# A change to a kernel

A Trainium2 kernel in raw Bass. Each change is traced through the code before it is run; then its result is given, and at the end why.

## The inputs

From the reference program:

~~~python
D_MODEL = 1024
BATCH = 1
SEQ = 512
DEPTH = 1
DEC_BATCH = 8
DEC_SEQ = 1
PAST_LEN = 2048
PAGE_SIZE = 128
HEAD_DIM = 64
D_MIX = D_MODEL
GROUP_W = D_MIX // 4
C_CONV = GROUP_W
H_NSA = GROUP_W // HEAD_DIM
H_MOBA = GROUP_W // HEAD_DIM
C_POOL = GROUP_W
CONV_W = 31
L_CMP = 32
CMP_STRIDE = 16
L_SEL = 64
N_SEL = 16
WINDOW = 512
MOBA_BLOCK = 256
MOBA_TOPK = 3
POOL_WINDOWS = (2, 4, 8, 16)
POOL_GROUPS = len(POOL_WINDOWS)
POOL_GW = C_POOL // POOL_GROUPS
POOL_MAX = max(POOL_WINDOWS)
D_FF = 4 * D_MODEL
ALPHA = (2 * DEPTH) ** 0.25
BETA = (8 * DEPTH) ** -0.25
LN_EPS = 1e-5
Q_CHUNK = 64
WIN_QBLOCK = 128
ATTN_SCALE = HEAD_DIM ** -0.5
N_CONV_IN = 2 * C_CONV
N_NSA_Q = H_NSA * HEAD_DIM
N_NSA_KV = 6 * HEAD_DIM
N_NSA_G = 3 * H_NSA
N_MOBA_IN = 3 * H_MOBA * HEAD_DIM
N_POOL_IN = C_POOL
N_IN = N_CONV_IN + N_NSA_Q + N_NSA_KV + N_NSA_G + N_MOBA_IN + N_POOL_IN
IN_SPLITS = tuple(int(s) for s in np.cumsum([N_CONV_IN, N_NSA_Q, N_NSA_KV, N_NSA_G, N_MOBA_IN]))
~~~

The reference program's inputs, by name, type and shape:

~~~text
x_prompt: float32 [1, 512, 1024]
x_sample: float32 [8, 1, 1024]
cache_moba_kv: float32 [1, 160, 128, 2, 4, 64]
cache_nsa_kv: float32 [1, 160, 128, 4, 64]
state_nsa_win: float32 [1, 8, 512, 2, 64]
state_conv: float32 [1, 8, 30, 256]
state_pool: float32 [1, 8, 15, 256]
page_table: int32 [8, 16]
w_in: float32 [1, 1024, 2188]
conv_dw: float32 [1, 31, 256]
conv_dw_b: float32 [1, 256]
conv_ln_g: float32 [1, 256]
conv_ln_b: float32 [1, 256]
conv_pw: float32 [1, 256, 256]
nsa_cmp_pos: float32 [1, 2, 32, 64]
nsa_cmp_w1: float32 [1, 2, 2048, 64]
nsa_cmp_w2: float32 [1, 2, 64, 64]
pool_w: float32 [1, 4, 64, 64]
pool_scale: float32 [1, 256]
w_out: float32 [1, 1024, 1024]
ln1_g: float32 [1, 1024]
ln1_b: float32 [1, 1024]
w_up: float32 [1, 1024, 4096]
w_down: float32 [1, 4096, 1024]
ln2_g: float32 [1, 1024]
ln2_b: float32 [1, 1024]
~~~

## The kernel

This version passes the check below. Parts that the changes do not touch are left out, as marked.

~~~python
import concourse.bass as bass
from concourse import mybir
from contextlib import ExitStack
import numpy as np
F32 = mybir.dt.float32
F32R = mybir.dt.float32r
BF16 = mybir.dt.bfloat16
I32 = mybir.dt.int32
ALU = mybir.AluOpType
ACT = mybir.ActivationFunctionType
AX = mybir.AxisListType
P = 128
D = 1024
KT = D // P
T, B = 512, 8
NT = T + B
HALF = NT // 2
NX = NT + 2
H, HD = 4, 64
PAGE, PAGES = 128, 16
NPOOL = 160
NCHUNK = 128
NCMP = NCHUNK - 1
NCMP_P = T // 16 - 1
NSELB = 33
CW = 31
ALPHA = 2.0 ** 0.25
EPS = 1e-5
NEG = -1e30
FF = 4 * D
NG = 4
QT = T // P
S_CMP, S_Q, S_KSEL, S_KWIN, S_V, S_GATE, S_CA, S_CG, S_PO, S_MQ, S_MK, S_MV = 0, 1, 3, 4, 5, 6, 7, 9, 11, 13, 15, 17
NSLOT = 19
PANEL_SLOT = [S_CA, S_CG, S_CMP, S_Q, S_Q + 1, S_CA + 1, S_CG + 1, S_PO, S_PO + 1, S_MQ, S_MQ + 1,
              S_KSEL, S_V, S_MK, S_MK + 1, S_MV, S_MV + 1]
NSA_PANEL = 5
N_IN_PANELS = len(PANEL_SLOT)
NGATE, GW = 12, 32
ROW_SLOTS = [(S_GATE, S_KSEL, S_V, S_KWIN), (S_Q, S_Q + 1, S_MQ, S_MQ + 1), (S_MK, S_MK + 1, S_MV, S_MV + 1)]
MIX_SLOT = [S_CA, S_CA + 1, S_Q, S_Q + 1, S_MQ, S_MQ + 1, S_PO, S_PO + 1]
MIX_ORDER = [0, 1, 6, 7, 2, 3, 4, 5]
OUT0 = N_IN_PANELS
FFN = []
# ... lines 45 to 47 left out
N_PANELS = FF0 + len(FFN)
LAST = N_PANELS - KT
AHEAD = [(LAST - 6,), (LAST - 5,), (LAST - 4,), (LAST - 3,), (LAST - 2,), (LAST - 1, LAST, LAST + 1), (LAST + 2, LAST + 3), (LAST + 4, LAST + 5)]
UPS_END = FF0 + max(_q for _q, _f in enumerate(FFN) if _f[0] == "up") + 1
NRAW, NW = 3, 2
NCONSTS = 7
C_ID, C_COVER, C_DELTA, C_HM, C_INVC, C_INVW, C_PICK, C_GSUM, C_HM4 = 0, 128, 161, 169, 173, 205, 207, 223, 235
NCONST = 239
M_ID, M_ROW, M_COL, M_CMP = 0, HD, HD + 2 * P, HD + 4 * P
NMASK = (M_CMP + T) // 2
V_DW, V_DWB, V_CG, V_CB, V_PS, V_G1, V_B1, V_G2, V_B2, V_POS, V_W2, V_PW, V_PO = (
    0, 62, 64, 66, 68, 70, 78, 86, 94, 102, 134, 198, 710)
NVEC = 966
ROWS = [r for _i in range(QT) for r in [("cmp", 0, _i)] + [(_k, _t, _i) for _k in ("sel", "win") for _t in range(2)]]
NR0 = len(ROWS)
ROWS += [("moba", _t, _i) for _i in reversed(range(QT)) for _t in range(2)]
NR = len(ROWS)
COLS = [c for _t in range(2) for c in [("cmp", _t, 0)] + [(_k, _t, _j) for _k in ("sel", "win") for _j in range(QT)]]
COLS += [("moba", _t, _j) for _t in range(2) for _j in range(QT)]
NC = len(COLS)
OUTS_OF = [("nsa", 0), ("nsa", 1), ("moba", 0), ("moba", 1)]
BRANCH = {"cmp": 0, "sel": 1, "win": 2, "moba": 3}
def out_of(n):
    kind, t, j = COLS[n]
    return OUTS_OF.index(("moba" if kind == "moba" else "nsa", t))
COL_FIRST = [n == 0 or out_of(n) != out_of(n - 1) for n in range(NC)]
COL_LAST = [n == NC - 1 or out_of(n) != out_of(n + 1) for n in range(NC)]
MU = B * 4
MB = MU // 2
def col_banks(n):
    return (0, 3) if COLS[n][0] == "moba" and n % 2 else (4, 5)
ATT_PANEL = 13
ROW_PIECES = (4, 9, 9, 6)
MB1, PAIR_T = 10, 10.5
SELV_POOL = (1, 3, 5)
NCN = sum(c[0] != "moba" for c in COLS)
ALONE = CW
TAPS = [(k, 0) for k in range(ALONE)]
for _q in range(CW):
    TAPS += [(ALONE + _q, 0)] * (ALONE + _q < CW) + [(_q, 1)]
TAPS_BEHIND = {1: 6, 2: 6, 3: 6, 4: 6, 5: 7, 6: 8, 7: 8, 8: 8, 9: 7}
PIECES = 4
def timeline():
# ... lines 91 to 93 left out
    def panel(i, mid=()):
        out = []
        ahead = 2 if i >= OUT0 else 1
        if i >= LAST - KT:
            for m in AHEAD[i - LAST + KT]:
                out += [("split", m)] + ([("load_panel", m + 2)] if m + 2 < N_PANELS else [])
            return out + [("mm", i)] + list(mid) + [("evac", i)]
        if i + ahead < N_PANELS and i + ahead != OUT0:
            out.append(("split", i + ahead))
        if i + NRAW + ahead - 1 < N_PANELS and (i >= OUT0 or i + NRAW < OUT0):
            out.append(("load_panel", i + NRAW + ahead - 1))
        out.append(("mm", i))
        out += list(mid)
        out.append(("evac", i))
        return out
    def spread(atoms, extras):
        out = []
        n = len(atoms)
        for q, s in enumerate(atoms):
            out.append(s)
            out += [e for e in extras[q * len(extras) // n:(q + 1) * len(extras) // n] if e]
        return out
    def pieces(i, first, n, extras):
        out = [s for s in panel(i) if s[0] not in ("mm", "evac")]
        atoms = [s for q in range(n) for s in (("mm", i, q, n), ("row", first + q))]
        if i == ATT_PANEL:
            r = [s for s in atoms if s[0] == "row"]
            m = [("mm", i, q, KT) for q in range(KT)]
            return (out + m[:1] + [("kv", B)] + m[1:3] + [("csc", 0)] + m[3:4] + [("zcols", 0)] + m[4:6] + r[:1] + m[6:7] + r[1:2] + m[7:8]
                    + [("evac", i)] + extras + r[2:])
        if i == N_IN_PANELS - 1:
            atoms = [s for q in range(n) for s in (("mm", i, q, n + 2), ("row", first + q))]
            return out + spread(atoms, extras) + [("lse", 0), ("lse", 1)] + [("mm", i, q, n + 2) for q in (n, n + 1)] + [("evac", i)]
        return out + spread(atoms[:-1] + [("evac", i), atoms[-1]], extras)
    def merged(*streams):
        steps = [s for stream in streams for s in stream]
        return [s for _, s in sorted(steps, key=lambda p: p[0])]
    taps = 0
    pending = []
    att = 0
    M = lambda lo, hi: [s for g in range(lo, hi) for s in (("mu", g), None, ("mt", g), None, ("mp", g), None)]
    extras = {13: [("ctr", 0), ("zrow", 0)],
              14: [("cimp", 0), ("win", 0), None, None, None, ("winsum", 0), None, None] + M(0, 3),
              15: M(3, 4) + [("topk", 0)] + M(4, 5) + [("zrow", 1)] + M(5, 7),
              16: M(7, MB1)}
    for i in range(N_IN_PANELS):
        b = i - NSA_PANEL
        if i >= ATT_PANEL:
            tl += pieces(i, att, ROW_PIECES[i - ATT_PANEL], extras[i])
            att += ROW_PIECES[i - ATT_PANEL]
        else:
            step = panel(i, pending)
            if i == 0:
                at_ = step.index(("mm", 0))
                step[at_:at_ + 1] = [("mm", 0, 0, PIECES), ("gate", 0)] + [("mm", 0, q, PIECES) for q in range(1, PIECES)]
            if i == 4:
                at_ = step.index(("mm", 4))
                step[at_:at_ + 1] = [("mm", 4, 0, 2), ("cmpp", 0), ("mm", 4, 1, 2)]
            tl += step
        pending = []
# ... lines 154 to 165 left out
        if i == NSA_PANEL:
            tl.append(("qn", 0))
        if i == ATT_PANEL - 1:
            tl.append(("pool", 1))
        if 0 <= b < B:
# ... lines 171 to 183 left out
        if i == 8:
            tl += [("out_early", 0), ("pdiff", 0)]
        if i == 10:
            tl += [("cmean", 0), ("pool", 0), ("pdiff", 1), ("qm", 0), ("out_conv", 0)]
        if i == 11:
            tl += [("cvar", 0)]
        if i == 12:
            tl += [("cpw", 0), ("load_lo", 0)]
    rows = []
    head = [(0, ("out_z", 0)), (0, ("prep", 0)), (0.3, ("zrow", 2)), (0.5, ("vrow", 0)), (0.6, ("vrow", 1)),
            (2.5, ("lset", 0)), (3.3, ("own", 0)), (7.7, ("own", 1)), (12.1, ("own", 2)), (3.4, ("msplit", 0)), (7.8, ("msplit", 1))]
    units = []
    for g in range(MB1, MB):
        at_ = 1 + PAIR_T * (g - MB1)
        units += [(at_, ("mu", g)), (at_ + 3, ("mt", g)), (at_ + 4.5, ("mp", g))]
        units += [(at_, ("selv", k)) for k in range(6 * (g - MB1), 6 * (g - MB1 + 1)) if k < 4 * B]
    end = 1 + PAIR_T * (MB - MB1)
    join = [(8 + 2 * k, ("stat", k)) for k in range(5)] + [(18.5, ("comba", 0)), (19.8, ("combe", 0)), (20.9, ("comba", 1)), (22.5, ("comba", 2)), (25.8, ("backa", 0))]
    for b in range(B):
        at_ = 29 + (end - 38) / B * b
        join += [(at_ - 3, ("psc", b))] + [(at_ + 2.5 * c, ("st", b, c)) for c in range(2)] + [(at_ + 6.5, ("spv", b))]
        if b < NRAW:
            join.append((at_ + 6, ("load_panel", OUT0 + b)))
    join += [(end, ("fino", 0)), (end, ("msplit", 2)), (end, ("msplit", 3)), (end + 1, ("load_x", 1)), (end + 1, ("split", OUT0)), (end + 20, ("split", OUT0 + 1)), (end + 20, ("load_panel", OUT0 + NRAW)), (end + 9, ("fina", 0)),
             (end + 13, ("msplit", 4)), (end + 13, ("msplit", 5))]
    cols = []
    for n in range(NC + 1):
        at_ = 5 + (end - 8) / NCN * n if n < NCN else end + 1 + 2.5 * (n - NCN)
        if n < NC:
            cols.append((at_, ("cq", n)))
        if n:
            cols.append((at_ + 1.2, ("cv", n - 1)))
            if COL_LAST[n - 1]:
                cols.append((at_ + 1.3, ("ao", out_of(n - 1))))
    last = [(end, ("statm", 0)), (end + 0.1, ("combm", 0)), (end + 6.5, ("combe", 1)), (end + 8, ("combm", 1)), (end + 9.5, ("combm", 2)), (end + 12, ("backm", 0)), (end + 15.5, ("mpv", 0)), (end + 19, ("finm", 0)),
            (end + 25, ("msplit", 6)), (end + 25, ("msplit", 7))]
    tl += merged(head, rows, units, join, cols, last)
    def tail(n, m):
        out = {1: [("xsum", n)]}.get(m, [])
        out = out + [("pre", n, k) for k in {2: (3, 4), 3: (5,), 4: (6, 7)}.get(m, ())]
        return out + [("xs", n, k) for k in {2: (0,), 3: (1, 2), 4: (3, 4), 5: (5,), 6: (6,), 7: (7,)}.get(m, ())]
    for i in range(OUT0, FF0):
        tl += panel(i, [("smean", 0)] if i == OUT0 + 2 else []) + tail(0, i - OUT0)
    for i in range(FF0, LAST):
        step = panel(i)
        if i == FF0:
            at_ = step.index(("evac", i))
            step[at_:at_] = [("ln", 0), ("lnv", 0)]
        tl += step
        if i - FF0 < KT:
# ... lines 234 to 236 left out
    tl += [("split", LAST + 6), ("split", LAST + 7)]
    behind = {KT: [("ln", 1)], KT + 1: [("lnv", 1), ("ysub", 0)]}
    behind |= {KT + 2 + q: [("y", 0, 2 * q), ("y", 0, 2 * q + 1)] for q in range(KT // 2)}
    for q in range(2 * KT):
        h, k = q // KT, q % KT
        tl += [("mmh", q)] + ([("smean", 1 + h)] if k == 2 else []) + [("evach", q)] + tail(1 + h, k) + behind.get(q, [])
    tl += [("ln", 2), ("lnv", 2)] + [("y", 1, k) for k in range(KT)]
    return tl
TL = timeline()
Y_POOL_SUB = (3, 4, 5, 6, 7)
Y_SUB, Y_MUL = [], []
# ... lines 248 to 250 left out
ACC = []
for _s in TL:
    if _s[0] == "mm" and (len(_s) == 2 or _s[2] == 0):
        ACC.append(("mm", _s[1]))
    if _s[0] == "mmh":
        ACC.append(_s)
    if _s[0] in ("pool", "cmean", "cvar") or _s == ("gate", 1):
        ACC.append(_s)
    if _s[0] == "cpw":
        ACC += [("cpw", 0), ("cpw", 1)]
NACC1 = ACC.index(("mm", OUT0))
NACC0 = ACC.index(("mm", ATT_PANEL))
NACCF = ACC.index(("mm", FF0))
PAIR = [1 if NACC0 <= n < NACC1 else (n + (n < NACC0)) % 2 if n < NACCF else (0, 1, 3)[(n - NACCF) % 3] for n in range(len(ACC))]
PAIR = [-1 if k[0] == "mmh" else p for k, p in zip(ACC, PAIR)]
ACC_NO = {k: n for n, k in enumerate(ACC)}
def split_no(n):
    return PIECES + n
def reader(key):
    kind, n = key
    if kind == "mm":
        return int(n >= OUT0)
    if kind == "mmh":
        return 1
    return {"pool": 0, "gate": 0, "cmean": 1, "cvar": 0, "cpw": 0}[kind]
def nread(key):
    r = reader(key)
    return sum(reader(k) == r for k in ACC[:ACC_NO[key] + 1])
USES = [[], [], [], []]
for _s in TL:
    _k, _n = _s[:2]
    _banks = {"csc": (0,), "ctr": (1,), "cimp": (0, 1), "win": (0, 1), "mp": (1,), "mt": (1,), "stat": (2,), "backa": (2,), "st": (2,), "fina": (2,),
              "statm": (0, 1, 2), "backm": (2,), "mpv": (1, 2), "finm": (1,)}.get(_k, ())
    if _k in ("zrow", "vrow"):
        _banks = (_n % 2,)
    if _k == "mu":
        _banks = (0,)
    if _k == "lset":
# ... lines 289 to 291 left out
def nth(bank, step):
    return USES[bank].index(step)
def build(nc, a, o):
    ctx = ExitStack()
    with ctx:
        def sem(name):
            return ctx.enter_context(nc.semaphore(name))
        at = [16512]
        def place(name, shape, dt=F32, offset=None):
            size = 4
            for s in shape[1:]:
                size *= s
            if offset is None:
                offset = at[0]
                at[0] += (size + 31) // 32 * 32
            return nc.alloc_sbuf_tensor_at(name, shape, dt, offset=offset)
# ... lines 308 to 320 left out
        at[0] = o_a + 16384
        nsa_ring = place("nsa_ring", [P, 2, PAGES, 192])
        o_m = at[0]
        moba_lo = place("moba_lo", [P, 2, 4, 512])
        winK = place("winK", [P, B, 256], F32, o_a)
        winV = place("winV", [P, B, 4, HD], F32, o_a + 8192)
        PT = place("PT", [P, 2, 2, T], F32, o_a + 16384)
        XR = place("XR", [P, QT, P], F32, o_a + 16384 + 4096)
        moba_hi = place("moba_hi", [P, 2, 4, 512], F32, o_a + 24576)
        moba_ring = [moba_lo[:, 0], moba_lo[:, 1], moba_hi[:, 0], moba_hi[:, 1]]
        selV = [place(f"selV{b}", [P, PAGES, HD], F32, o_raw + ((OUT0 + b) % NRAW if b < NRAW else b) * PAGES * HD * 4 if b < B - 1 else o_op + (KT + 6) * NT * 4) for b in range(B)]
        WB = place("WB", [B, 11, P], F32, o_op + 2 * NT * 4)
        hidH = [place(f"hidH{g}", [P, KT, NT], F32R, (o_z, o_op)[g]) for g in range(2)]
        hidL = [place(f"hidL{g}", [P, KT, NT], F32R, (o_z, o_op)[g] + KT * NT * 4) for g in range(2)]
        oxH = place("oxH", [P, KT, NX], F32R, o_z + 2 * KT * NT * 4)
        oxL = place("oxL", [P, KT, NX], F32R, o_z + 2 * KT * NT * 4 + KT * NX * 4)
        o_after_hid = o_z + 2 * KT * NT * 4 + 2 * KT * NX * 4
        relu = place("relu", [P, 2, NT], F32, o_after_hid)
        hsq = place("hsq", [P, 2, NT], F32, o_after_hid + 2 * NT * 4)
# ... lines 340 to 343 left out
        def last_sum(n, k):
            return ("mmh", (n - 1) * KT + k) if n else ("mm", OUT0 + k)
        def centred(eng, n, k):
            if k < 3:
                eng.wait_ge(ln_d, 3 * n + k + 1)
            else:
                read(eng, last_sum(n, k))
        def part_of(n):
            return slice((n - 1) * HALF, n * HALF) if n else slice(0, NT)
        def sums_before(n):
            return n * (KT - 2) + (n > 0)
# ... lines 355 to 364 left out
        def wslot(i):
            if i >= LAST:
                k = i - LAST
                return X0 + k if k < 4 else Z0 if k == KT - 1 else wslot(LAST - 7 + k)
            return i % NW if i < OUT0 else (i - OUT0) % (NW + 1)
        def wtiles(low, i):
            s = wslot(i)
            if s < NW:
                return (wH, wL)[low][:, s]
            if s == NW:
                return (wH3, wL3)[low][:, :, :]
            return (wHx, wLx)[low][:, s - X0] if s < Z0 else (wHz, wLz)[low][:, :, :]
        def wuser(i):
            return max([m for m in range(i) if wslot(m) == wslot(i)], default=None)
        zc = place("zc", [P, 2, CW - 1 + T], F32, o_m)
        sc = place("sc", [P, 2, B, CW], F32, o_m + 4352)
# ... lines 381 to 385 left out
        OM = place("OM", [P, MB, HD], F32, o_a)
# ... lines 387 to 403 left out
        QM = place("QM", [P, 2, B, 36])
# ... lines 405 to 439 left out
        page_ids = place("page_ids", [1, B * PAGES], I32)
# ... lines 441 to 453 left out
        psum = ctx.enter_context(nc.psum_tensor("psum", [P, 8, 512], F32))
        def acc(key):
            p = PAIR[ACC_NO[key]]
            return psum[:, 2 * p:2 * p + 2, :]
        def read(eng, key):
            eng.wait_ge(acc_read[reader(key)], nread(key))
        def bank_read(eng, k, step):
            eng.wait_ge(bfree[k], nth(k, step) + 1)
# ... lines 462 to 465 left out
        moba_in = [sem(f"moba_in{i}") for i in range(4)]
        win_in, state_in, masks_in = sem("win_in"), sem("state_in"), sem("masks_in")
        selv_in = [sem(f"selv_in{b}") for b in range(B)]
        out_state, out_z, out_y, out_early, out_conv, out_rows = (
            sem("out_state"), sem("out_z"), sem("out_y"), sem("out_early"), sem("out_conv"), sem("out_rows"))
        xh_done, xl_done = sem("xh_done"), sem("xl_done")
        h_done, l_done, mm_done = sem("h_done"), sem("l_done"), sem("mm_done")
# ... lines 473 to 492 left out
        win_mm, win_exp, win_l = sem("win_mm"), sem("win_exp"), sem("win_l")
        ms_mm, mmax, mt_mm, mp_mm, om_done = (
            sem("ms_mm"), sem("mmax"), sem("mt_mm"), sem("mp_mm"), sem("om_done"))
        stat_mm, comb_sub, comb_exp, wb_done, back_mm = (
            sem("stat_mm"), sem("comb_sub"), sem("comb_exp"), sem("wb_done"), sem("back_mm"))
# ... lines 498 to 510 left out
        def _(sp_):
            def load_panel(i):
                if i >= NRAW:
                    sp_.wait_ge(l_done, split_no(i - NRAW))
                if OUT0 <= i < OUT0 + NRAW:
                    sp_.wait_ge(spv_mm, i - OUT0 + 1)
                dst = raw[:, i % NRAW, :]
                sp_.dma_start(dst, a["panels"][i]).then_inc(raw_in[i % NRAW], 16)
            def pages(first, n):
                return nc.values_load_multi_w_load_instructions(
                    page_ids[0:1, first:first + n], [mybir.EngineType.SP])[1]
            def load_unit(q):
                for p, v in enumerate(pages(q * 4, 4)):
                    sp_.dma_start(moba_ring[q % 4][:, p, :],
                                  a["moba_pages"][bass.ds(v, 1)].rearrange("a p n -> (a p) n")).then_inc(moba_in[q % 4], 16)
            for kind, n, *part in TL:
                if kind == "load_panel":
                    load_panel(n)
                elif kind == "load_x" and n == 0:
                    for k in range(KT):
                        sp_.dma_start(xres[:, k, :], a["xT"][:, k, :]).then_inc(xk_in[k], 16)
                        if k < 2:
# ... lines 533 to 536 left out
                elif kind == "load_small":
                    sp_.dma_start(page_ids[:, :], a["page_table"]).then_inc(ids_in, 16)
                    sp_.dma_start(cst[:, :], a["consts"]).then_inc(small_in, 16)
                    sp_.dma_start(vec[:, :], a["vecs"]).then_inc(small_in, 16)
# ... lines 541 to 546 left out
                elif kind == "load_nsa":
                    if n == 1:
                        sp_.wait_ge(cmp_mm, 1)
                    if n >= 2:
                        sp_.wait_ge(ssel_mm, n - 1)
                    for p, v in enumerate(pages(n * PAGES, PAGES)):
                        sp_.dma_start(nsa_ring[:, n % 2, p, :],
                                      a["nsa_pages"][bass.ds(v, 1)].rearrange("a p n -> (a p) n")).then_inc(nsa_in[n % 2], 16)
                elif kind == "load_post":
                    sp_.wait_ge(ssel_mm, B)
                    sp_.wait_ge(kc_done, B + 1)
                    sp_.wait_ge(conv_done, 1)
                    sp_.wait_ge(vtap, len(TAPS))
                    sp_.wait_ge(cpw_mm, 2)
                    sp_.wait_ge(pool_mm, 2)
                    sp_.dma_start(mask_words[:, :], a["masks"]).then_inc(masks_in, 16)
                    sp_.dma_start(winK[:, :, :], a["winK"]).then_inc(win_in, 16)
                    sp_.dma_start(winV[:, :, :, :], a["winV"]).then_inc(win_in, 16)
                    load_unit(2)
                    load_unit(3)
                elif kind == "out_early":
                    read(sp_, ("mm", PANEL_SLOT.index(S_PO + 1)))
                    sp_.dma_start(o["z_cmp"], zT[:, S_CMP, :]).then_inc(out_early, 16)
                    sp_.dma_start(o["pool_prompt"], zT[:, S_PO:S_PO + 2, T - 15:T]).then_inc(out_early, 16)
                elif kind == "out_conv":
                    sp_.wait_ge(glu_done, 4)
                    sp_.dma_start(o["conv_prompt"], zc[:, :, T:T + CW - 1]).then_inc(out_conv, 16)
                    sp_.dma_start(o["conv_sample"], sc[:, :, :, :]).then_inc(out_conv, 16)
                    sp_.wait_ge(pool_d, 1)
                    sp_.dma_start(o["pool_sample"], sp[:, :, :, :]).then_inc(out_conv, 16)
                elif kind == "load_lo":
                    sp_.wait_ge(out_conv, 16 * 3)
                    load_unit(0)
                    load_unit(1)
                elif kind == "out_z":
                    read(sp_, ("mm", N_IN_PANELS - 1))
                    sp_.dma_start(o["z_ksel"], zT[0:HD, S_KSEL, :]).then_inc(out_z, 16)
                    sp_.dma_start(o["z_kwin"], zT[0:HD, S_KWIN, :]).then_inc(out_z, 16)
                    sp_.dma_start(o["z_v"], zT[:, S_V, :]).then_inc(out_z, 16)
                    sp_.dma_start(o["z_moba"], zT[:, S_MK:S_MK + 4, :]).then_inc(out_z, 16)
                elif kind == "zrow" and n == 0:
                    bank_read(sp_, 0, ("zrow", 0))
                    sp_.dma_start(o["win_sample"][:, T - 1, 0:HD], zs[:, 3, 0:HD]).then_inc(out_rows, 16)
                    sp_.dma_start(o["win_sample"][:, T - 1, HD:P], zs[:, 2, HD:P]).then_inc(out_rows, 16)
                elif kind == "mp" and 2 * n + 4 < MU:
                    sp_.wait_ge(mp_mm, n + 1)
                    load_unit(2 * n + 4)
                elif kind == "selv" and n // 4 not in SELV_POOL:
                    if n == 0:
                        sp_.wait_ge(mm_done, N_IN_PANELS)
                    for p, v in enumerate(pages(4 * n, 4), 4 * n):
                        sp_.dma_start(selV[p // PAGES][:, p % PAGES, :],
                                      a["selv_pages"][bass.ds(v, 1)].rearrange("a p n -> (a p) n")).then_inc(selv_in[p // PAGES], 16)
                elif kind == "load_x" and n == 1:
                    sp_.wait_ge(st_mm, 2 * B)
                    sp_.dma_start(xres[:, :, :], a["xT"]).then_inc(x_in, 16)
# ... lines 603 to 608 left out
            sp_.wait_ge(out_state, 16)
            sp_.wait_ge(out_z, 16 * 4)
            sp_.wait_ge(out_early, 32)
            sp_.wait_ge(out_conv, 48)
# ... lines 613 to 615 left out
        def _(pe):
            mm = nc.tensor.matmul
            def acc_wait(key):
                n = ACC_NO[key]
                last = [m for m in range(n) if PAIR[m] == PAIR[n]]
                if last:
                    read(pe, ACC[last[-1]])
                if n == NACCF + 2:
                    pe.wait_ge(ln_var, 1)
                if n >= NACC1 and n < NACC1 + 2:
                    for k in range(3):
                        pe.wait_ge(bfree[k], len(USES[k]))
            def gate(g):
                if g == 0:
                    pe.wait_ge(gate_in, 16)
                for hf in range(2):
                    for j in range(4):
                        k = 4 * g + j
                        if hf == 0:
                            pe.wait_ge(xk_in[k], 16)
                        last = mm(acc(("gate", 1))[32 * j:32 * j + 32, hf, 0:HALF], wgate[:, k * GW:(k + 1) * GW],
                                  xres[:, k, hf * HALF:(hf + 1) * HALF], start=(g == 0), stop=(g == 1), skip_group_check=True)
                if g == 1:
                    last.then_inc(gate_mm, 1)
            def panel(i, q=0, parts=1):
# ... lines 641 to 658 left out
                order = MIX_ORDER if OUT0 <= i < FF0 else range(KT)
                for t, k in list(enumerate(order))[q * KT // parts:(q + 1) * KT // parts]:
                    if i == OUT0:
                        pe.wait_ge(mixl, t + 1)
# ... lines 663 to 668 left out
                    a_h, a_l = w_h[:, k, :], w_l[:, k, :]
                    for j, (w, x) in enumerate(((a_h, xh), (a_h, xl), (a_l, xh))):
                        for hf in range(2):
                            cols = NX - HALF if hf and x.shape[2] == NX else HALF
# ... lines 673 to 692 left out
            def compress(rhs, n, halves=range(2)):
                for kv in halves:
                    for r in range(8):
                        last = mm(psum[:, 4, kv * 256:kv * 256 + n], w1[:, kv * 8 + r, :], rhs(kv, r),
                                  start=(r == 0), stop=(r == 7))
                if kv:
                    last.then_inc(cmp_mm, 1)
            def cmp_kv(idx, n):
                pe.wait_ge(hid_done, idx + 1)
                if idx:
                    pe.wait_ge(kc_done, idx)
                mm(psum[0:HD, 5, 0:n], vec[0:HD, V_W2:V_W2 + HD], hu[0:HD, 0, 0:n], start=True, stop=True)
                mm(psum[0:n, 5, 256:256 + HD], hu[HD:P, 0, 0:n], vec[HD:P, V_W2:V_W2 + HD], start=True, stop=True).then_inc(kv_mm, 1)
            def sel_scores(b):
                if b:
                    pe.wait_ge(ssel_sub, b)
                for j in range(4):
                    for half in range(2):
                        rows = slice(HD * half, HD * half + HD)
                        last = mm(psum[32 * j:32 * j + 32, 6 + half, 0:4 * HD], (QNa, QNb)[half][rows, b, :],
                                  nsa_ring[rows, b % 2, 4 * j:4 * j + 4, P:192], start=True, stop=True, skip_group_check=True)
                last.then_inc(ssel_mm, 1)
# ... lines 715 to 802 left out
            def bank(k, step):
                n = nth(k, step)
                if n:
                    pe.wait_ge(bfree[k], n)
                else:
                    read(pe, ACC[max(m for m in range(NACC1) if PAIR[m] == k // 2)])
# ... lines 809 to 811 left out
            for step in TL:
# ... lines 813 to 845 left out
                elif kind == "zrow":
# ... lines 847 to 853 left out
                    last.then_inc(zr_mm, 1)
                elif kind == "vrow":
                    bank(n % 2, step)
                    read(pe, ("mm", PANEL_SLOT.index(S_MV + n)))
# ... lines 858 to 907 left out
                elif kind == "ctr":
# ... lines 909 to 912 left out
                    last.then_inc(ctr_mm, 1)
                elif kind == "cimp":
                    bank(0, step)
                    bank(1, step)
                    pe.wait_ge(ctr_done, 1)
                    mm(psum[0:B, 0, 0:NSELB], ps_small[0:NCMP, 16:16 + B], cst[0:NCMP, C_COVER:C_COVER + NSELB], start=True, stop=True)
                    for b in range(B):
                        c, j = b // 4, b % 4
                        last = mm(psum[32 * j:32 * j + 32, 1, c * HD:(c + 1) * HD], PcT[0:NCMP, c, 32 * j:32 * j + 32],
                                  vc[0:NCMP, b, :], start=True, stop=True, skip_group_check=True)
                    last.then_inc(cimp_mm, 1)
                elif kind == "win":
                    bank(0, step)
                    bank(1, step)
                    pe.wait_ge(win_in, 32)
                    for b in range(B):
                        for j in range(4):
                            half, g = j // 2, j % 2
                            last = mm(psum[32 * j:32 * j + 32, b // 4, b % 4 * P:(b % 4 + 1) * P], (QNa, QNb)[half][:, b, :],
                                      winK[:, b, g * P:(g + 1) * P], start=True, stop=True, skip_group_check=True)
                    last.then_inc(win_mm, 1)
                elif kind == "mu":
                    bank(0, step)
                    if n == 0:
                        pe.wait_ge(qm_done, 1)
                    for e in range(2):
# ... lines 939 to 943 left out
                        for hp in range(2):
                            for j in range(4):
                                last = mm(psum[32 * j:32 * j + 32, 0, 0:P], QM[:, hp, u // 4, H * (1 - e):H * (1 - e) + 32],
                                          moba_ring[u % 4][:, j, hp * P:(hp + 1) * P], start=(e == 0 and hp == 0), stop=(e == 1 and hp == 1),
                                          skip_group_check=True)
                    last.then_inc(ms_mm, 1)
                elif kind == "mt":
                    bank(1, step)
                    bank_read(pe, 0, ("mu", n))
                    nc.tensor.transpose(psum[:, 1, 0:P], Pm[:, n % 2, :], ident).then_inc(mt_mm, 1)
                elif kind == "mp":
                    bank(1, step)
                    for e in range(2):
                        for j in range(4):
                            last = mm(psum[32 * j:32 * j + 32, 1, 0:256], PTm2[:, P * e + 32 * j:P * e + 32 * j + 32],
                                      moba_ring[(2 * n + e) % 4][:, j, 256:512], start=(e == 0), stop=(e == 1), skip_group_check=True)
                    last.then_inc(mp_mm, 1)
                elif kind == "stat":
                    bank(2, step)
                    if n == 0:
                        pe.wait_ge(win_l, 1)
                    for s, src in enumerate(stats[n]):
                        last = nc.tensor.transpose(psum[0:B, 2, s * P:(s + 1) * P], src, ident)
                    last.then_inc(stat_mm, 1)
                elif kind == "statm":
                    for k in range(3):
                        bank(k, step)
                        for s, src in enumerate(statsm[k]):
                            last = nc.tensor.transpose(psum[0:B, k, s * P:(s + 1) * P], src, ident)
                    last.then_inc(stat_mm, 1)
# ... lines 974 to 994 left out
                    else:
                        last = nc.tensor.transpose(psum[:, 2, 0:P], Pwin[:, n, :], ident)
                    last.then_inc(st_mm, 1)
                elif kind == "spv":
                    b = n
                    if b == 0:
                        read(pe, ACC[max(m for m in range(NACC1) if PAIR[m] == 1)])
                        mm(psum[:, 3, :], zeros[:, :], Psel[:, 0, :], start=True, stop=False, skip_group_check=True)
                    pe.wait_ge(selv_in[b], 16 * PAGES)
                    out = [psum[32 * j:32 * j + H, 3, b * HD:(b + 1) * HD] for j in range(4)]
                    V = selV[b]
                    for k in range(2):
                        bank_read(pe, 2, ("st", b, k))
                    for p in range(PAGES):
                        mm(out[p % 4], PTs[:, b % 2, p, :], V[:, p, :], start=False, stop=False, skip_group_check=True)
                    for w in range(4):
                        mm(out[w], PTw[:, b % 2, w, :], winV[:, b, w, :], start=False, stop=False, skip_group_check=True)
                    mm(out[0], wnew[:, 0, b, :], zs[:, 2, 0:HD], start=False, stop=False, skip_group_check=True)
                    mm(out[1], wnew[:, 2, b, :], zs[:, 2, HD:P], start=False, stop=(b == B - 1), skip_group_check=True).then_inc(spv_mm, 1)
# ... lines 1014 to 1069 left out
        def _(act):
            fn = nc.scalar.activation
            steps = [0]
            def chain(ins):
                steps[0] += 1
                ins.then_inc(ach, 1)
                act.wait_ge(ach, steps[0])
            def zview(ap):
                return ap.rearrange("p (a b) -> p a b", a=2)
            up_no = 0
            for step in TL:
# ... lines 1081 to 1084 left out
                elif kind == "split":
# ... lines 1086 to 1093 left out
                    elif wslot(n) == NW:
                        act.wait_ge(mp_mm, MB)
                        act.wait_ge(st_mm, 2 * B)
                    if n in (OUT0, OUT0 + 1):
# ... lines 1098 to 1261 left out
                elif kind == "msplit":
# ... lines 1263 to 1272 left out
                    fn(opH[:, k, :], zT[:, MIX_SLOT[k], :], ACT.Copy).then_inc(mixh, 1)
                elif kind == "evac" and n >= FF0 and FFN[n - FF0][0] == "up":
                    g, m = FFN[n - FF0][1:]
                    act.wait_ge(up_t, up_no + 1)
# ... lines 1277 to 1282 left out
                elif kind == "xs":
                    k = part[0]
                    if k == 0 and n == 0:
                        act.wait_ge(out_z, 16 * 4)
                        act.wait_ge(smean_mm, 1)
                        fn(oxH[:, :, NT], vec[:, V_B1:V_B1 + KT], ACT.Copy)
# ... lines 1289 to 1309 left out
                       scale=vec[:, V_G1 + n:V_G1 + n + 1]).then_inc(ln_n, 1)
                elif kind == "y":
                    k, cols = part[0], part_of(n + 1)
                    act.wait_ge(vln, Y_MUL[k] if n else 4 + k)
                    fn(xres[:, k, cols], xres[:, k, cols], ACT.Identity, bias=vec[:, V_B2 + k:V_B2 + k + 1],
                       scale=vec[:, V_G2 + k:V_G2 + k + 1]).then_inc(ln_n, 1)
        @block.gpsimd
        def _(pool):
            steps = [0]
            def chain(ins):
                steps[0] += 1
                ins.then_inc(pch, 1)
                pool.wait_ge(pch, steps[0])
            for buf, value in ((mean1024[:, :], 1.0 / D), (mean256[:, :], 1.0 / 256), (onesc, 1.0), (epsc, EPS),
                               (QNa[:, :, :], 0.0), (QNb[:, :, :], 0.0), (QM[:, :, :, :], 0.0)):
                nc.gpsimd.memset(buf, value).then_inc(const_done, 1)
            up_no = 0
            for kind, n, *part in TL:
                if kind == "pdiff":
# ... lines 1329 to 1338 left out
                    def double(dst, src, w):
                        copy(dst[:, 0:w], src[:, 0:w])
                        chain(tt(dst[:, w:T], src[:, w:T], src[:, 0:T - w], ALU.add))
# ... lines 1342 to 1347 left out
                    for lo, s in ((0, pa), (HD, pb)):
                        q = slice(lo, lo + HD)
                        tt(pb[q, 0:16], s[q, 0:16], cst[q, C_INVC + 16 * n:C_INVC + 16 * n + 16], ALU.mult)
                        chain(nc.gpsimd.tensor_scalar(pb[q, 16:T], s[q, 16:T], cst[q, C_INVW + n:C_INVW + n + 1], None, ALU.mult))
                    for lo, w in ((0, w0), (HD, w1_)):
                        rows = slice(lo, lo + HD)
                        chain(copy(pb[rows, T:NT], sp[rows, n, :, 15]))
                        for k in range(1, w):
                            chain(tt(pb[rows, T:NT], pb[rows, T:NT], sp[rows, n, :, 15 - k], ALU.add))
                    chain(nc.gpsimd.tensor_scalar(pb[:, T:NT], pb[:, T:NT], cst[:, C_INVW + n:C_INVW + n + 1], None, ALU.mult))
                    tt(pb[:, :], pb[:, :], x, ALU.subtract).then_inc(pool_d, 1)
                if kind == "mp" and 2 * n + 5 < MU:
                    if n == 0:
                        pool.wait_ge(ids_in, 16)
                    pool.wait_ge(mp_mm, n + 1)
                    q = 2 * n + 5
                    for j in range(4):
                        v = pool.value_load(page_ids[0:1, 4 * q + j:4 * q + j + 1])
                        pool.dma_start(moba_ring[q % 4][:, j, :],
                                       a["moba_pages"][bass.ds(v, 1)].rearrange("a p n -> (a p) n")).then_inc(moba_odd[q % 4 // 2], 16)
                if kind == "selv" and n // 4 in SELV_POOL:
                    if n == 4:
                        pool.wait_ge(mm_done, N_IN_PANELS)
                    pool.wait_ge(mp_mm, MB1 + n // 6 - 1)
                    for p in range(n * 4, n * 4 + 4):
                        v = pool.value_load(page_ids[0:1, p:p + 1])
                        pool.dma_start(selV[p // PAGES][:, p % PAGES, :],
                                       a["selv_pages"][bass.ds(v, 1)].rearrange("a p n -> (a p) n")).then_inc(selv_in[p // PAGES], 16)
                elif kind == "xsum":
                    if n:
                        pool.wait_ge(ln_mm, 1)
                    read(pool, last_sum(n, 1))
                    cols = part_of(n)
                    nc.gpsimd.tensor_tensor(xsum[:, cols], xres[:, 0, cols], xres[:, 1, cols], ALU.add).then_inc(xsum_done, 1)
                elif kind == "xs" and 1 <= part[0] < KT - (n > 0):
# ... lines 1383 to 1400 left out
                elif kind == "ysub":
# ... lines 1402 to 1404 left out
                    for k in Y_POOL_SUB:
                        nc.gpsimd.tensor_tensor(xres[:, k, cols], xres[:, k, cols], dmean[:, cols], ALU.subtract).then_inc(ln_e, 1)
                elif kind == "evac" and n >= FF0 and FFN[n - FF0][0] == "up":
                    pool.wait_ge(relu_done, up_no + 1)
                    if up_no >= 2:
# ... lines 1410 to 1413 left out
        def _(dve):
            tt, ts, stt, red = nc.vector.tensor_tensor, nc.vector.tensor_scalar, nc.vector.scalar_tensor_tensor, nc.vector.tensor_reduce
            steps = [0]
            def chain(ins):
                steps[0] += 1
                ins.then_inc(vch, 1)
                dve.wait_ge(vch, steps[0])
            def zview(ap):
                return ap.rearrange("p (a b) -> p a b", a=2)
            def spread(ap, m):
                return ap.unsqueeze(len(ap.shape)).to_broadcast(list(ap.shape) + [m])
            def spread_at(ap, axis, m):
                shape = list(ap.shape)
                return ap.unsqueeze(axis).to_broadcast(shape[:axis] + [m] + shape[axis:])
            up_no = hid_no = 0
            taps = 0
            for step in TL:
# ... lines 1431 to 1439 left out
                elif kind == "xc":
                    if n == 0:
# ... lines 1442 to 1447 left out
                        nc.vector.tensor_copy(xc[:, :, :, 32:34], vec[:, V_POS:V_POS + 32].rearrange("p (k r h) -> p k r h", k=2, r=8)).then_inc(xc_done, 1)
                elif kind == "cmpp" or kind == "nsa":
                    idx = 0 if kind == "cmpp" else n + 1
                    m = NCMP if idx else NCMP_P
# ... lines 1452 to 1521 left out
                elif kind == "row":
# ... lines 1523 to 1527 left out
                    if rkind == "cmp":
                        nm = nmR[:, i, 0:H]
                        s = psum[:, b:b + 2, 0:2 * NCMP_P].rearrange("p e (s c) -> p e s c", s=2)
                        chain(red(nm.rearrange("p (s e) -> p e s", e=2), s, AX.X, ALU.max, negate=True))
                        ts(nm, nm, 1e20, None, ALU.min).then_inc(max_done, 1)
                    else:
                        c = H * BRANCH[rkind] + 2 * t
# ... lines 1535 to 1538 left out
                elif kind == "lse":
                    lo, hi = ((0, NGATE), (NGATE, 16))[n]
                    L = lR[:, :, lo:hi]
# ... lines 1542 to 1546 left out
                    else:
                        ts(L, L, 1e-30, None, ALU.max).then_inc(sum_done, 1)
                    dve.wait_ge(ln_done, n + 1)
                    tt(XR[:, :, :].rearrange("p i (c r) -> p i c r", c=8)[:, :, :, lo:hi], spread_at(nmR[:, :, lo:hi], 2, 8), spread_at(L, 2, 8),
# ... lines 1551 to 1618 left out
                elif kind == "mt":
                    dve.wait_ge(mt_mm, n + 1)
                    if n >= 1:
                        dve.wait_ge(mp_mm, n)
                    nc.vector.tensor_copy(
                        PTm2[:, :].rearrange("p (e x) -> p e x", e=2)[:, :, 0:P].rearrange("p e (j c) -> p e j c", j=4)[:, :, :, 0:H],
                        psum[:, 1, 0:P].rearrange("p (j c) -> p j c", j=4)[:, :, 0:2 * H].rearrange("p j (e h) -> p e j h", e=2)).then_inc(bfree[1], 1)
                elif kind == "mp":
                    dve.wait_ge(mp_mm, n + 1)
                    if n == 0:
                        dve.wait_ge(kv_mm, B + 1)
# ... lines 1630 to 1634 left out
                elif kind == "stat":
                    NM, LL = eb[:, 0], eb[:, 1]
# ... lines 1637 to 1651 left out
                elif kind == "statm":
                    NM, LL = eb[:, 0], eb[:, 1]
# ... lines 1654 to 1661 left out
                elif kind == "own":
                    NM, LL = eb[:, 0], eb[:, 1]
# ... lines 1664 to 1675 left out
                elif kind in ("comba", "combm"):
                    NM, LL, E = eb[:, 0], eb[:, 1], eb[:, 2]
# ... lines 1678 to 1835 left out
                elif kind == "xs":
# ... lines 1837 to 1845 left out
                    if n == 0:
                        if k == 0:
                            dve.wait_ge(out_z, 16 * 4)
                            dve.wait_ge(ln_h, 1)
                            for q, at_ in enumerate((V_B1, V_G1)):
# ... lines 1851 to 1893 left out
def layouts(x):
# ... lines 1895 to 1908 left out
    def panel(w, rows, c):
        return w[rows][:, c].reshape(KT, P, len(c)).transpose(1, 0, 2)
# ... lines 1911 to 1913 left out
    for kind, g, n in FFN:
# ... lines 1915 to 1924 left out
    win = x["state_nsa_win"][0]
# ... lines 1926 to 1930 left out
    def put(at, v, rows=slice(0, P)):
        v = np.asarray(v).reshape(v.shape[0], -1)
        vec[rows, at:at + v.shape[1]] = v
# ... lines 1934 to 1949 left out
    def rows(v):
        v = np.pad(v, ((0, 0), (0, 1), (0, 0)))
        return f(v.transpose(2, 0, 1).reshape(2, P, B, v.shape[1]).transpose(1, 0, 2, 3))
# ... lines 1953 to 1961 left out
    mask_words = f(np.tile(high, (2, 1))).view(np.float32)
# ... lines 1963 to 1989 left out
OUTS = {"y": (P, KT, NT), "z_cmp": (P, NT), "z_ksel": (HD, NT), "z_kwin": (HD, NT), "z_v": (P, NT), "z_moba": (P, 4, NT),
        "win_sample": (B, T, P), "conv_prompt": (P, 2, CW - 1), "conv_sample": (P, 2, B, CW),
        "pool_prompt": (P, 2, 15), "pool_sample": (P, 2, B, 16)}
def kernel(**inputs):
# ... lines 1994 to 1998 left out
    a = {k[3:]: nc.dram_tensor(k, v.shape, mybir.dt.from_np(v.dtype), kind="ExternalInput").ap() for k, v in arrays.items()}
    o = {k: nc.dram_tensor("out_" + k, s, F32, kind="ExternalOutput").ap() for k, s in OUTS.items()}
# ... lines 2001 to 2018 left out
~~~

## The check

Each version is built for the chip and then run in the instruction-level simulator with its race detector on. The run must end, and the outputs must be finite and agree with the reference within bounds. A version can fail by a data race, a semaphore race, a deadlock, NaN or inf, wrong values, a read of memory that it has not written, or a refusal by the build. The simulator fills memory that was never written with NaN and refuses most reads of bytes that still belong to an earlier tile. The race detector takes semaphore waits and drains, with what follows from them, as order. Queue order serves between TensorE's matmuls and transposes, except in the row-tile case below; on another engine it does not order a compute instruction's write after an earlier compute instruction's read, whatever the distance. It also counts as data races, when nothing orders them, two engines on one PSUM bank and 32-partition quadrant, reads included; two matmuls from different row tiles of one tiling mode into one bank and quadrant; and two Pool instructions in which different Q7 cores both read or both write the same 16 partitions, the cores being counted from each operand's start partition. A wait on an engine's compute instruction covers its earlier compute instructions. Most reads of SBUF or PSUM bytes last written under another tensor's name are refused, padding included.

## Change 1, to the kernel above

~~~diff
--- before.py
+++ after.py
@@ -78,7 +78,7 @@
     return (0, 3) if COLS[n][0] == "moba" and n % 2 else (4, 5)
 ATT_PANEL = 13
 ROW_PIECES = (4, 9, 9, 6)
-MB1, PAIR_T = 10, 10.5
+MB1, PAIR_T, SELV_T = 7, 7.1, 5
 SELV_POOL = (1, 3, 5)
 NCN = sum(c[0] != "moba" for c in COLS)
 ALONE = CW
@@ -124,6 +124,10 @@
         if i == N_IN_PANELS - 1:
             atoms = [s for q in range(n) for s in (("mm", i, q, n + 2), ("row", first + q))]
             return out + spread(atoms, extras) + [("lse", 0), ("lse", 1)] + [("mm", i, q, n + 2) for q in (n, n + 1)] + [("evac", i)]
+        if i == ATT_PANEL + 1:
+            behind = {1: [("mu", 0)], 3: [("mt", 0)], 4: out, 5: [("mp", 0)], 7: [("cimp", 0)], 9: [("win", 0)], 11: [("winsum", 0)],
+                      12: [("mu", 1)], 14: [("mt", 1)], 16: [("mp", 1)], 17: [("evac", i)]}
+            return [s for q, a_ in enumerate(atoms, 1) for s in [a_] + behind.get(q, [])]
         return out + spread(atoms[:-1] + [("evac", i), atoms[-1]], extras)
     def merged(*streams):
         steps = [s for stream in streams for s in stream]
@@ -133,9 +137,9 @@
     att = 0
     M = lambda lo, hi: [s for g in range(lo, hi) for s in (("mu", g), None, ("mt", g), None, ("mp", g), None)]
     extras = {13: [("ctr", 0), ("zrow", 0)],
-              14: [("cimp", 0), ("win", 0), None, None, None, ("winsum", 0), None, None] + M(0, 3),
-              15: M(3, 4) + [("topk", 0)] + M(4, 5) + [("zrow", 1)] + M(5, 7),
-              16: M(7, MB1)}
+              14: [],
+              15: M(2, 3) + [("topk", 0)] + M(3, 4) + [("zrow", 1)] + M(4, 5),
+              16: M(5, MB1)}
     for i in range(N_IN_PANELS):
         b = i - NSA_PANEL
         if i >= ATT_PANEL:
@@ -196,7 +200,7 @@
     for g in range(MB1, MB):
         at_ = 1 + PAIR_T * (g - MB1)
         units += [(at_, ("mu", g)), (at_ + 3, ("mt", g)), (at_ + 4.5, ("mp", g))]
-        units += [(at_, ("selv", k)) for k in range(6 * (g - MB1), 6 * (g - MB1 + 1)) if k < 4 * B]
+        units += [(at_, ("selv", k)) for k in range(SELV_T * (g - MB1), SELV_T * (g - MB1 + 1)) if k < 4 * B]
     end = 1 + PAIR_T * (MB - MB1)
     join = [(8 + 2 * k, ("stat", k)) for k in range(5)] + [(18.5, ("comba", 0)), (19.8, ("combe", 0)), (20.9, ("comba", 1)), (22.5, ("comba", 2)), (25.8, ("backa", 0))]
     for b in range(B):
@@ -327,7 +331,7 @@
         PT = place("PT", [P, 2, 2, T], F32, o_a + 16384)
         XR = place("XR", [P, QT, P], F32, o_a + 16384 + 4096)
         moba_hi = place("moba_hi", [P, 2, 4, 512], F32, o_a + 24576)
-        moba_ring = [moba_lo[:, 0], moba_lo[:, 1], moba_hi[:, 0], moba_hi[:, 1]]
+        moba_ring = [moba_hi[:, 0], moba_hi[:, 1], moba_lo[:, 0], moba_lo[:, 1]]
         selV = [place(f"selV{b}", [P, PAGES, HD], F32, o_raw + ((OUT0 + b) % NRAW if b < NRAW else b) * PAGES * HD * 4 if b < B - 1 else o_op + (KT + 6) * NT * 4) for b in range(B)]
         WB = place("WB", [B, 11, P], F32, o_op + 2 * NT * 4)
         hidH = [place(f"hidH{g}", [P, KT, NT], F32R, (o_z, o_op)[g]) for g in range(2)]
@@ -519,8 +523,8 @@
             def pages(first, n):
                 return nc.values_load_multi_w_load_instructions(
                     page_ids[0:1, first:first + n], [mybir.EngineType.SP])[1]
-            def load_unit(q):
-                for p, v in enumerate(pages(q * 4, 4)):
+            def load_unit(q, ids=None):
+                for p, v in enumerate(ids or pages(q * 4, 4)):
                     sp_.dma_start(moba_ring[q % 4][:, p, :],
                                   a["moba_pages"][bass.ds(v, 1)].rearrange("a p n -> (a p) n")).then_inc(moba_in[q % 4], 16)
             for kind, n, *part in TL:
@@ -560,10 +564,10 @@
                     sp_.wait_ge(cpw_mm, 2)
                     sp_.wait_ge(pool_mm, 2)
                     sp_.dma_start(mask_words[:, :], a["masks"]).then_inc(masks_in, 16)
+                    load_unit(0)
+                    load_unit(1)
                     sp_.dma_start(winK[:, :, :], a["winK"]).then_inc(win_in, 16)
                     sp_.dma_start(winV[:, :, :, :], a["winV"]).then_inc(win_in, 16)
-                    load_unit(2)
-                    load_unit(3)
                 elif kind == "out_early":
                     read(sp_, ("mm", PANEL_SLOT.index(S_PO + 1)))
                     sp_.dma_start(o["z_cmp"], zT[:, S_CMP, :]).then_inc(out_early, 16)
@@ -576,8 +580,8 @@
                     sp_.dma_start(o["pool_sample"], sp[:, :, :, :]).then_inc(out_conv, 16)
                 elif kind == "load_lo":
                     sp_.wait_ge(out_conv, 16 * 3)
-                    load_unit(0)
-                    load_unit(1)
+                    load_unit(2)
+                    load_unit(3)
                 elif kind == "out_z":
                     read(sp_, ("mm", N_IN_PANELS - 1))
                     sp_.dma_start(o["z_ksel"], zT[0:HD, S_KSEL, :]).then_inc(out_z, 16)
@@ -589,8 +593,9 @@
                     sp_.dma_start(o["win_sample"][:, T - 1, 0:HD], zs[:, 3, 0:HD]).then_inc(out_rows, 16)
                     sp_.dma_start(o["win_sample"][:, T - 1, HD:P], zs[:, 2, HD:P]).then_inc(out_rows, 16)
                 elif kind == "mp" and 2 * n + 4 < MU:
+                    ids = pages(4 * (2 * n + 4), 4)
                     sp_.wait_ge(mp_mm, n + 1)
-                    load_unit(2 * n + 4)
+                    load_unit(2 * n + 4, ids)
                 elif kind == "selv" and n // 4 not in SELV_POOL:
                     if n == 0:
                         sp_.wait_ge(mm_done, N_IN_PANELS)
@@ -1316,6 +1321,8 @@
         @block.gpsimd
         def _(pool):
             steps = [0]
+            def pool_pages(first):
+                return nc.values_load_multi_w_load_instructions(page_ids[0:1, first:first + 4], [mybir.EngineType.Pool])[1]
             def chain(ins):
                 steps[0] += 1
                 ins.then_inc(pch, 1)
@@ -1359,18 +1366,17 @@
                 if kind == "mp" and 2 * n + 5 < MU:
                     if n == 0:
                         pool.wait_ge(ids_in, 16)
+                    q = 2 * n + 5
+                    ids = pool_pages(4 * q)
                     pool.wait_ge(mp_mm, n + 1)
-                    q = 2 * n + 5
-                    for j in range(4):
-                        v = pool.value_load(page_ids[0:1, 4 * q + j:4 * q + j + 1])
+                    for j, v in enumerate(ids):
                         pool.dma_start(moba_ring[q % 4][:, j, :],
                                        a["moba_pages"][bass.ds(v, 1)].rearrange("a p n -> (a p) n")).then_inc(moba_odd[q % 4 // 2], 16)
                 if kind == "selv" and n // 4 in SELV_POOL:
                     if n == 4:
                         pool.wait_ge(mm_done, N_IN_PANELS)
-                    pool.wait_ge(mp_mm, MB1 + n // 6 - 1)
-                    for p in range(n * 4, n * 4 + 4):
-                        v = pool.value_load(page_ids[0:1, p:p + 1])
+                    pool.wait_ge(mp_mm, MB1 + n // SELV_T - 1)
+                    for p, v in enumerate(pool_pages(n * 4), n * 4):
                         pool.dma_start(selV[p // PAGES][:, p % PAGES, :],
                                        a["selv_pages"][bass.ds(v, 1)].rearrange("a p n -> (a p) n")).then_inc(selv_in[p // PAGES], 16)
                 elif kind == "xsum":
~~~

### Trace

1. The hunks, in order.
 - Constants: `MB1` 10→7, `PAIR_T` 10.5→7.1, new `SELV_T` = 5.
 - `pieces`: a new branch for panel 14 places mu/mt/mp 0 before cimp, win and winsum, and pair 1 after them. Banks 0 and 1, Pm, PTm2, OM and winK are touched.
 - `extras`: 14 becomes empty, 15 takes pairs 2 to 4, 16 takes pairs 5 and 6.
 - `units`: five selv steps per pair instead of six.
 - `moba_ring`: slots 0,1 become moba_hi and slots 2,3 moba_lo.
 - `load_unit`: takes optional ids.
 - `load_post`: units 0,1 are issued before winK/winV. `load_lo`: units 2,3.
 - SP `mp`: the page ids are read before the wait.
 - Pool: `pool_pages` replaces the single loads, and the selv wait uses `SELV_T`.

2. Panel 14's step list. `ROW_PIECES[1]` = 9, so `atoms` has 18 entries, alternating mm and row. Position 17 is `("mm", 14, 8, 9)`, the last part, and `("evac", 14)` follows it, then row 18. `out` (the split of panel 15) moves behind position 4. `i + NRAW < OUT0` is 17 < 17, false, so no load_panel sits in it. Panel 15's mm still comes after its split. All entries of `atoms` survive. This closes.

3. Is every pair present once and in order? Panel 14 gives 0,1; panel 15 gives 2, 3, 4; panel 16 gives `M(5, 7)` = 5,6; `units` gives 7 to 15. That is 16 = MB. `topk` comes after cimp in panel 14. `ctr` is in panel 13, before cimp. Nothing is missing.

4. Ring slots. Unit u uses slot `u % 4`. Units 0,1 go to moba_hi at o_a+24576..40960, where nsa_ring (o_a+16384..40960) ended. `load_post` waits `ssel_mm` at B before them. PT takes 8192 bytes from o_a+16384 and stops at 24576, clear of moba_hi. Units 2,3 go to moba_lo at o_m, over zc and sc. `load_lo` waits `out_conv` 48, and conv_done and vtap are waited in `load_post`, whose place in TL is left out. Before the change the same regions were loaded at the same two steps, only under other unit numbers. For later reuse, `mp` 0 loads unit 4 into slot 0 after `mp_mm` 1, on SP; unit 5 goes to slot 1 after `mp_mm` 1, on Pool. The last readers of both slots are in mp 0, so the reuse is covered. The last trip is mp 13: units 30 and 31. The waits in mu are left out.

5. Page ids read earlier: `ids = pages(...)` only reads page_ids. SP has already read ids for load_nsa, and Pool waits `ids_in` at n == 0 before its first `pool_pages`. Pool's selv steps come after that. Nothing writes page_ids again in the printed lines. This closes.

6. selv and spv. Nine pairs at five per pair cover 32 steps; groups 0 to 6 are used, the last at 1 + 7.1·6 = 43.6. end = 1 + 63.9 = 64.9. spv b sits at 35.5 + 3.36·b: spv 0 needs selv 0..3 (group 0, time 1), spv 7 (59) needs selv 28..31 (groups 5 and 6, time at most 43.6). Could SP block at load_panel OUT0+b, at 35 + 3.36·b, waiting `spv_mm` b+1, while PE needs SP? The steps that spv 0, 1 and 2 need (35.5, 38.9, 42.2) are at times 1, at most 8.1, and 15.2, all issued before. No cycle. Pool's wait for n = 4 is `mp_mm` ≥ 7 + 0 − 1 = 6; for n = 23 it is 7 + 4 − 1 = 10, and mp 9 is at 1 + 14.2 + 4.5 = 19.7, before group 4 at 29.4. These are met.

7. PSUM banks. `USES` is built from TL, so the order for bank 0 becomes mu 0, cimp, win, mu 1, and for bank 1 mt 0, mp 0, cimp, win, mt 1, with row-type uses elsewhere. Each PE use waits the count of all earlier ones through `bank`. Counts follow the new order, so even releases by different engines come one at a time. This holds for the printed consumers.

8. Moving pair 0 ahead of win also moves what DVE writes for pair 0. Where does it write? `OM = place("OM", [P, MB, HD], F32, o_a)` takes 16·64·4 = 4096 bytes, o_a..o_a+4096. `winK = place("winK", [P, B, 256], F32, o_a)` takes 8·256·4 = 8192 bytes from the same o_a. So OM lies over winK of batches 0 to 3, and the block of pair 0 would be bytes 0..256, the first 64 columns of winK batch 0. No printed line gives o_a another value between the two placements.

9. Is winK dead when OM is first written? In the old order, PE ran win before mp 0. PE's win had waited `pe.wait_ge(win_in, 32)`, matmuls complete in program order (the Trainium skill's TensorE page), and DVE's `dve.wait_ge(mp_mm, n + 1)` therefore stood behind both the DMA and the reads of winK. In the new order `5: [("mp", 0)]` comes before `9: [("win", 0)]`. mp 0 on PE needs the ring units 0 and 1, PTm2 and bank 1; none of these has `win_in` behind it.

10. Could another wait carry that order? The DMA of winK waits on SP for ssel_mm, kc_done, conv_done, vtap, cpw_mm and pool_mm, all earlier than mp 0; none is mp_mm or om_done. SP issues unit 0, unit 1, then winK and winV. The arrival of units 0 and 1 does not imply winK's: the Trainium skill's DMA page says DMAs on one queue are not ordered in completion, and winK was issued later anyway. DVE's `mp` at n == 0 adds only `dve.wait_ge(kv_mm, B + 1)`, a PE count from panel 13, with no `win_in` behind it. The first printed waiter on `win_in` is PE's win, four atoms later. The five lines of DVE's mp that store the result (1630 to 1634) are left out; OM's [P, MB, HD] shape, one block per pair, and `om_done` point to that store being there, though the exact line is not printed.

11. What follows? The DMA's write of winK and DVE's write of OM block 0 touch the same bytes with nothing between them, whatever the timing. Even if the DMA lands first, PE's win then waits `bank(0, step)`, which counts the release that DVE makes in cimp, behind its work for mp 0, and reads winK batch 0 where OM was written last; that read would be refused or give wrong scores. It comes after both writes, so the write pair is met first.

12. Weighing. The ring swap, ids, selv pacing and PSUM order all close. The remaining place is OM over winK: a race between the winK load and the vector write of pair 0 is expected on every schedule, with the refused read of winK behind it. The doubt is the unseen store lines, and which of the two reports comes first. The forecast is a data race.

Verdict before the run: it fails with a data race (chance of passing: 10 in 100).

### Result

The version read memory that it had not written, or went out of bounds.

~~~text
RuntimeError: Attempt to read data for sbuf tensor winK_59 (id: 16) accessed memory that's potentially conflicting with
  - OM_98 (line 311, 
~~~

## Trying a fix

Steps 8 to 11 of the trace found this fault. The refused tensor `winK_59` and the conflicting `OM_98` are step 8's two tensors from `o_a`; the refusal fits the later read of step 11. The message is cut after "line 311,", so whatever followed is not shown.

~~~diff
--- before.py
+++ after.py
@@ -126,5 +126,5 @@
             return out + spread(atoms, extras) + [("lse", 0), ("lse", 1)] + [("mm", i, q, n + 2) for q in (n, n + 1)] + [("evac", i)]
         if i == ATT_PANEL + 1:
-            behind = {1: [("mu", 0)], 3: [("mt", 0)], 4: out, 5: [("mp", 0)], 7: [("cimp", 0)], 9: [("win", 0)], 11: [("winsum", 0)],
+            behind = {1: [("mu", 0)], 3: [("mt", 0)], 4: out, 5: [("cimp", 0)], 7: [("win", 0)], 9: [("winsum", 0)], 11: [("mp", 0)],
                       12: [("mu", 1)], 14: [("mt", 1)], 16: [("mp", 1)], 17: [("evac", i)]}
             return [s for q, a_ in enumerate(atoms, 1) for s in [a_] + behind.get(q, [])]
~~~

PE now runs `win`, behind `win_in`, before `mp` 0, so DVE's wait on `mp_mm` again orders its OM write after winK's load and reads. `mu` 0 and `mt` 0 stay early, and no space is added. `USES` follows the new list, and `winsum` precedes `mp` 0, so a release made there cannot block it. The risk is a left-out scratch tensor shared by `cimp`, `winsum` and the half-finished pair, or a second hidden fault; a pass is likely. Chance of passing: 82 in 100.

The patched version passed the check.

The pass confirms that with `mp` 0 behind `win` the refusal is gone and no second fault shows; the patched version was not run on a chip. It cures the fault: `OM` is stored after the load and the last reads of `winK`. The lines that make the store (1630 to 1634) are left out; that it stands behind `mp_mm` and writes `OM` rests on the printed wait and on the message, which names `OM` as the tensor in conflict. `mu` 0 and `mt` 0 stay early, but `mp` 0, and with it the loads of units 4 and 5, moves behind `cimp`, `win` and `winsum`.

## Why change 1 failed

The check's rule decides: most reads of bytes last written under another tensor's name are refused, and `win`'s read of `winK` is one of them. Before the change, `win` preceded every `mp` on PE, so Vector's wait on `mp_mm` carried both the end of the load and the end of the reads; matmuls complete in program order, as step 9 takes from the Trainium skill.

A chip would be harmed, by the code's own aliasing: either `OM` overwrites keys that `win` still needs, or a late load overwrites pair 0's result. Not run.

The trace in hindsight. Steps 8 to 10 reach the cause. Step 11 goes wrong in ranking: "It comes after both writes, so the write pair is met first." It took for granted that the unordered write pair would be what the run reports. Step 12 carried this into its forecast of a data race.

Step 11 itself held the other half, the read by `win` after both writes. The place of `load_post` in TL is left out, and no printed wait keeps its load of `winK` from landing before the store, so that was a timing to reckon with. With that timing the read is refused.

The missing edge between load and store, found in step 10, still looks real from the printed waits. The message neither confirms nor denies it. The patched version has the edge, since `win` waits on `win_in` before `mp` 0.

To carry over. When a step that writes a buffer is moved ahead of the last reader of another buffer that shares bytes with it, check that reader's program position first. If it now follows the write, and its bytes are not written afresh in between, expect the refused read as readily as a race with the load.
